# A change to a kernel

A Trainium2 kernel in raw Bass. Each change is traced through the code before it is run; then its result is given, and at the end why.

## The inputs

From the reference program:

~~~python
D_MODEL = 1024
BATCH = 1
SEQ = 256
DEPTH = 2
HEAD_DIM = 64
A_HEADS = D_MODEL // (4 * HEAD_DIM)
B_HEADS = D_MODEL // (2 * HEAD_DIM)
C_HEADS = D_MODEL // HEAD_DIM
A_QK = A_HEADS * 2 * HEAD_DIM
A_VW = A_HEADS * 2 * HEAD_DIM
B_W = B_HEADS * HEAD_DIM
C_W = C_HEADS * HEAD_DIM
EVEN_SPLITS = (A_QK, 2 * A_QK, 2 * A_QK + A_VW, 2 * A_QK + A_VW + B_W,
               2 * A_QK + A_VW + 2 * B_W, 2 * A_QK + A_VW + 3 * B_W)
EVEN_IN = 2 * A_QK + A_VW + 3 * B_W + B_HEADS
EVEN_OUT = A_VW + B_W
N_GROUPS = 4
N_EXPERTS = 8
TOP_K = 2
D_EXPERT = D_MODEL // 2
ROPE_THETA = 10000.0
Q_BLOCK = 128
RMS_EPS = 1e-6
FORGET_BIAS = 3.0
MAX_POS_OFFSET = 1024
kernel_name = 'hybrid_diff_fox_stickbreak_hmoe'
_drawn_inputs = setup_inputs
def setup_inputs(seed: int = 0) -> dict:
    key = jax.random.key(seed)
    ks = jax.random.split(key, 32)
    f32 = jnp.float32
    def nrm(k, shape, s):
        return jax.random.normal(k, shape, f32) * s
    n_even = (DEPTH + 1) // 2
    n_odd = DEPTH // 2
    D = D_MODEL
    positions = (jnp.arange(SEQ, dtype=jnp.int32)[None, :]
                 + jax.random.randint(ks[2], (BATCH, 1), 0, MAX_POS_OFFSET, dtype=jnp.int32))
    return {
        'x': nrm(ks[0], (BATCH, SEQ, D), 1.0),
        'c': nrm(ks[1], (BATCH, D), 1.0),
        'positions': positions,
        'mod_w': nrm(ks[3], (DEPTH, D, 6 * D), 0.5 * D ** -0.5),
        'mod_b': nrm(ks[4], (DEPTH, 6 * D), 0.02),
        'norm1_g': 1.0 + nrm(ks[5], (DEPTH, D), 0.02),
        'norm2_g': 1.0 + nrm(ks[6], (DEPTH, D), 0.02),
        'ev_w_in': nrm(ks[7], (n_even, D, EVEN_IN), D ** -0.5),
        'ev_b_f': FORGET_BIAS + nrm(ks[8], (n_even, B_HEADS), 0.5),
        'ev_qn_a': 1.0 + nrm(ks[9], (n_even, HEAD_DIM), 0.02),
        'ev_kn_a': 1.0 + nrm(ks[10], (n_even, HEAD_DIM), 0.02),
        'ev_lam': nrm(ks[11], (n_even, 4, HEAD_DIM), 0.1),
        'ev_subln_g': 1.0 + nrm(ks[12], (n_even, 2 * HEAD_DIM), 0.02),
        'ev_qn_b': 1.0 + nrm(ks[13], (n_even, HEAD_DIM), 0.02),
        'ev_kn_b': 1.0 + nrm(ks[14], (n_even, HEAD_DIM), 0.02),
        'ev_w_out': nrm(ks[15], (n_even, EVEN_OUT, D), EVEN_OUT ** -0.5),
        'od_w_in': nrm(ks[16], (n_odd, D, 3 * C_W), D ** -0.5),
        'od_w_out': nrm(ks[17], (n_odd, C_W, D), C_W ** -0.5),
        'moe_w_gr': nrm(ks[18], (DEPTH, D, N_GROUPS), D ** -0.5),
        'moe_b_gr': nrm(ks[19], (DEPTH, N_GROUPS), 0.01),
        'moe_w_er': nrm(ks[20], (DEPTH, N_GROUPS, D, N_EXPERTS), D ** -0.5),
        'moe_b_er': nrm(ks[21], (DEPTH, N_GROUPS, N_EXPERTS), 0.01),
        'moe_w1': nrm(ks[22], (DEPTH, N_GROUPS, N_EXPERTS, D, D_EXPERT), D ** -0.5),
        'moe_w3': nrm(ks[23], (DEPTH, N_GROUPS, N_EXPERTS, D, D_EXPERT), D ** -0.5),
        'moe_w2': nrm(ks[24], (DEPTH, N_GROUPS, N_EXPERTS, D_EXPERT, D), D_EXPERT ** -0.5),
    }
def setup_inputs(seed=0):
    import zlib
    import numpy as np
    out = dict(_drawn_inputs(seed))
    spreads = {}
    factors = {'norm1_g': 6.726,
     'norm2_g': 3.399,
     'ev_qn_a': 8.0,
     'ev_kn_a': 8.0,
     'ev_lam': 2.701,
     'ev_subln_g': 8.0,
     'ev_qn_b': 8.0,
     'ev_kn_b': 8.0,
     'moe_b_gr': 8.0,
     'moe_b_er': 6.251}
    for name, (base, spread) in spreads.items():
        noise = np.random.default_rng([zlib.crc32(name.encode()), seed]).standard_normal(out[name].shape)
        drawn = base * np.exp(spread * noise) if base else spread * noise
        out[name] = __import__('jax').numpy.asarray(drawn.astype(out[name].dtype))
    for name, factor in factors.items():
        out[name] = (out[name] * factor).astype(out[name].dtype)
    return out
~~~

## The kernel

This version passes the check below. Parts that the changes do not touch are left out, as marked.

~~~python
import math
from contextlib import ExitStack
import numpy as np
import concourse.bass as bass
from concourse import mybir
ALU = mybir.AluOpType
ACT = mybir.ActivationFunctionType
F32 = mybir.dt.float32
I32 = mybir.dt.int32
AX_X = mybir.AxisListType.X
P = 128
D = 1024
T = 256
TT = T // P
KC = D // P
DEPTH = 2
HD = 64
NHH = 16
GROUPS = 4
EXPERTS = 8
NE = GROUPS * EXPERTS
LOGITS = GROUPS + NE
FE = D // 2
FC = FE // P
# ... lines 25 to 27 left out
COL = 512
RING = 6
MOD_UNITS = 6 * D // COL
IN_UNITS = 6
# ... lines 32 to 43 stand in the diff
SCALE = HD ** -0.5
EPS = 1e-6
# ... lines 46 to 56 left out
    def link(self, ins):
        self.n += 1
        ins.then_inc(self.sem, 1)
        self.eng.wait_ge(self.sem, self.n + self.more)
class Machine:
    pass
def allocate(nc, ctx):
# ... lines 64 to 68 left out
    m.bank = [ctx.enter_context(nc.psum_tensor(f"bank{i}", [P, COL], F32)) for i in range(8)]
    m.ring = sb("ring", [P, RING, KC * COL])
    m.x = sb("x", [P, TT, D])
    m.h = sb("h", [P, TT, D])
    m.hT = sb("hT", [P, KC, T])
    m.mod = sb("mod", [P, 6, D])
    m.g_row = sb("g_row", [P, D])
# ... lines 76 to 82 stand in the diff
    m.hidT = m.region[:, 2 * D + FE:3 * D].rearrange("p (c s) -> p c s", c=FC)
    m.silu = m.region[:, 3 * D:3 * D + FE]
    m.sel = m.region[:, 3 * D + FE:3 * D + FE + TT * P].rearrange("p (t s) -> p t s", t=TT)
    m.sel_gate = m.region[:, 4 * D:4 * D + TT * P].rearrange("p (t s) -> p t s", t=TT)
    m.back = m.region[:, 4 * D + TT * P:4 * D + 2 * TT * P].rearrange("p (t s) -> p t s", t=TT)
    m.raw = [sb(f"raw{i}", [P, COL]) for i in range(2)]
# ... lines 89 to 95 stand in the diff
    m.c_act = sb("c_act", [P, KC])
    m.c_wide = sb("c_wide", [P, KC, 32])
    m.ident = sb("ident", [P, P])
# ... lines 99 to 116 left out
    m.sub_g = sb("sub_g", [P, 2 * HD])
# ... lines 118 to 127 left out
    m.sq_sum = sb("sq_sum", [P, 8])
    m.rstd = sb("rstd", [P, 8])
    m.low = sb("low", [P, NHH, TT])
    m.row_sum = sb("row_sum", [P, NHH, TT])
    m.row_inv = sb("row_inv", [P, NHH, TT])
# ... lines 133 to 146 left out
    m.ring_full = [sem(f"ring_full{i}") for i in range(RING)]
    m.ring_used = sem("ring_used")
    m.got = {n: sem(f"got_{n}") for n in ("x", "c", "small", "mod_b", "mod_b_gate2", "g_row", "router")}
    m.stored = sem("stored")
    m.dve_step = sem("dve_step")
    m.act_step = sem("act_step")
    m.pool_step = sem("pool_step")
    names = """consts rows_ready c_act_done c_ready mod_part_copied mod_sum mod_ready sq_done var_ready rstd_done h_ready hT_turned hT_copied
# ... lines 155 to 161 stand in the diff
    for l in range(DEPTH):
        for path in ("first", "more"):
# ... lines 164 to 166 left out
        for i in range(RING):
            m.moe[l, "more"][f"full{i}"] = sem(f"more_full{i}_{l}")
# ... lines 169 to 172 left out
def slot_of(unit):
    return unit % RING
# ... lines 175 to 181 left out
def expert_unit(m, a, l, quad, u):
    which, rest = divmod(u, 4)
    part, pair = divmod(rest, 2)
    w = a[("moe_w1", "moe_w3", "moe_w2")[which]][l]
    v = w.rearrange("g (s j) (p k) f -> (g s) p j (k f)", s=2, p=P)
    v = v[bass.ds(quad, 1), :, 2 * pair:2 * pair + 2, part * 2 * D:(part + 1) * 2 * D]
# ... lines 188 to 207 stand in the diff
        for u in range(DENSE_UNITS):
# ... lines 209 to 215 stand in the diff
                g = g0 + u
                sp.wait_ge(m.ring_used, g - RING + 1 + QUAD_UNITS * quad)
                sp.dma_start(slot_pair(m, slot_of(g)), expert_unit(m, a, l, quad, u)).then_inc(
                    m.ring_full[slot_of(g)], 16)
        s = m.moe[l, "more"]
        sp.wait_ge(m.s["over_ready"], l + 1)
        with sp.Fori(1, ROUNDS) as r:
            with sp.If(sp.value_load(m.over_i[0:1, bass.ds(r, 1)]) > 0):
                sp.wait_ge(m.ring_used, g0 + QUAD_UNITS * QUADS)
                with sp.Fori(0, QUADS) as quad:
                    n = (r - 1) * QUADS + quad
                    for u in range(QUAD_UNITS):
                        if u >= RING:
                            sp.wait_ge(s["used"], QUAD_UNITS * n + u - RING + 1)
                        sp.dma_start(slot_pair(m, u % RING), expert_unit(m, a, l, quad, u)).then_inc(
                            s[f"full{u % RING}"], 16)
                    sp.wait_ge(s["used"], QUAD_UNITS * (n + 1))
                    sp.sem_inc(s["quads"], 1)
    rows = out.rearrange("b (t p) d -> p (b t) d", p=P)
    for i in range(OUT_UNITS * TT):
        t, half = divmod(i, OUT_UNITS)
        cols = slice(half * COL, (half + 1) * COL)
# ... lines 238 to 244 stand in the diff
        return pool.affine_select(out=tile, in_=tile, compare_op=op, fill=fill, base=base,
                                  pattern=pattern, channel_multiplier=mult)
    pool.memset(m.ones[:, :], 1.0).then_inc(done, 1)
    pool.memset(m.zeros[:, :], 0.0).then_inc(done, 1)
# ... lines 249 to 259 left out
    for lo in (0, 2 * P):
# ... lines 261 to 278 left out
    for lo, base in ((0, -1), (P, P - 1), (2 * P, -1)):
        mask(m.carry[:, lo:lo + P], [[-1, P]], 1, ALU.is_gt, 0.0, base=base).then_inc(m.s["carry_ready"], 1)
    for hh in range(NHH):
# ... lines 282 to 321 left out
def program_tensor(pe, m):
    s, bank = m.s, m.bank
    def full(g):
        pe.wait_ge(m.ring_full[slot_of(g)], fills(g))
    def mod_products(l, j):
        g = l * LAYER_UNITS + MOD_AT[j]
        full(g)
        if j >= FIRST_MOD:
            pe.wait_ge(s["mod_ready"], MOD_UNITS * l + min(j, LATE_MOD))
        elif j >= 2:
            pe.wait_ge(s["mod_part_copied"], MOD_UNITS * l + j - 1)
        w = slot_wide(m, slot_of(g))
        for k in range(KC):
            q = 32 * (k % 4)
            last = pe.matmul(bank[mod_bank(j)][q:q + 32, :], m.c_wide[:, k, :], w[:, k, :],
                             start=(k < 4), stop=(k >= 4), skip_group_check=True, tile_position=(0, q))
        last.then_inc(m.ring_used, 1)
    def mod_sums(l, j):
        pe.wait_ge(s["mod_part_copied"], MOD_UNITS * l + j + 1)
        if 2 <= j < FIRST_MOD:
            pe.wait_ge(s["mod_ready"], MOD_UNITS * l + j - 1)
        pe.wait_ge(m.got["mod_b" if j < LATE_MOD else "mod_b_gate2"], 16 * (l + 1))
        b = bank[mod_sum_bank(j)]
        row, half = divmod(j, 2)
        pe.matmul(b[:, :], m.quarter[:, :], mod_part(m, j), start=True, stop=False)
        pe.matmul(b[:, :], m.ones[0:1, 0:P], m.mod[0:1, row, half * COL:(half + 1) * COL],
                  start=False, stop=True).then_inc(s["mod_sum"], 1)
    def turn_tokens(ready, turned, n):
        for t in range(TT):
            pe.wait_ge(ready, TT * n + t + 1)
            for k in range(KC):
                last = pe.transpose(bank[4 + 2 * t + k // 4][:, (k % 4) * P:(k % 4 + 1) * P],
                                    m.h[:, t, k:D:KC], m.ident[:, :])
            last.then_inc(turned, 1)
    def products(b, t, w, cols=COL):
        for k in range(KC):
            last = pe.matmul(bank[b][:, 0:cols], m.hT[:, k, t * P:(t + 1) * P], w[:, k, :],
                             start=(k == 0), stop=(k == KC - 1))
        return last
    def forget_gates():
        pe.wait_ge(m.got["small"], 16 * SMALL_LOADS)
        for t in range(TT):
            for k in range(KC):
                last = pe.matmul(bank[7][:, 8 * t:8 * t + 8], m.hT[:, k, t * P:(t + 1) * P], m.f_w[:, k, :],
                                 start=(k == 0), stop=(k == KC - 1))
        last.then_inc(s["f_out"], 1)
    def forget_sums():
        pe.wait_ge(s["f_ready"], 2)
        f0, f1 = m.log_f[:, 0, :], m.log_f[:, 1, :]
        pe.matmul(bank[7][:, 16:24], m.upper[:, :], f0, start=True, stop=True)
        pe.matmul(bank[7][:, 24:32], m.ones[:, 0:P], f0, start=True, stop=False)
        pe.matmul(bank[7][:, 24:32], m.upper[:, :], f1, start=False, stop=True)
        f0, f1 = m.log_f2[:, 0, :], m.log_f2[:, 1, :]
# ... lines 375 to 427 stand in the diff
                pe.wait_ge(s["rows_ready"], 2)
        if hh >= 2:
            pe.wait_ge(s["sc_moved"] if l == 0 else s["sb_arg"], hh - 1)
        for t, lo, n in ((0, 0, P), (1, P, T)):
            q = m.qk[64 * half:64 * half + 64, a, c, t * P:(t + 1) * P]
            k = m.qk[64 * half:64 * half + 64, a + 1, c, 0:n]
            last = pe.matmul(b[:, lo:lo + n], q, k, start=True, stop=not fox, skip_group_check=True)
            if fox:
                last = pe.matmul(b[:, lo:lo + n], m.head_row[64 * half:64 * half + 64, hh - 8, :],
                                 m.cum_k[64 * half:64 * half + 64, 0:n],
                                 start=False, stop=True, skip_group_check=True)
        last.then_inc(s["scored"], 1)
# ... lines 440 to 445 stand in the diff
    def mix_values(l, w, n):
        pe.wait_ge(s["pT_copied"], n + 1)
        if l == 0 and w < 4:
            out, wide = w * 2 * HD, 2 * HD
# ... lines 450 to 466 stand in the diff
                n = 12 * l + w
                if l == 1:
                    pe.wait_ge(s["sb_masked"], w + 1)
# ... lines 470 to 472 left out
                    pe.wait_ge(s["prob_done"], 2 * (hh + 1))
                turn_weights(l, w, m.pr[0 if l == 0 and w < 4 else hh % 2], n)
# ... lines 475 to 493 stand in the diff
            pe.wait_ge(s["hT_copied"], 2 * TT * (2 * l + 1) + 2 * (t + 1))
            b = bank[0][0:LOGITS, t * P:(t + 1) * P]
            for k in range(KC):
                pe.matmul(b, m.r_w[:, l, k, :], m.hT[:, k, t * P:(t + 1) * P], start=(k == 0), stop=False)
            last = pe.matmul(b, m.r_b[0:1, l, :], m.ones[0:1, 0:P], start=False, stop=True)
        last.then_inc(s["routed"], 1)
        mod_sums(l, LATE_MOD)
        pe.wait_ge(s["logits_copied"], l + 1)
        for t in range(TT):
            last = pe.transpose(bank[0][:, T + LOGITS * t:T + LOGITS * (t + 1)], m.tmp[0:LOGITS, t * P:(t + 1) * P],
# ... lines 504 to 515 left out
    def quad_of_experts(e, n, slots, landed, used):
        pe.wait_ge(e["sel_made"], 4 * n + 4)
        for k in range(KC):
            for t in range(TT):
                last = pe.matmul(bank[2 + k // 4][:, (k % 4) * P:(k % 4 + 1) * P], m.h[:, t, k:D:KC],
# ... lines 521 to 523 left out
        for which in range(2):
# ... lines 525 to 560 left out
        for half in range(2):
# ... lines 562 to 564 left out
    def experts(l):
        g0 = l * LAYER_UNITS + DENSE_UNITS
# ... lines 567 to 586 left out
    for l in range(DEPTH):
        for j in range(FIRST_MOD):
            mod_products(l, j)
            if 0 < j < FIRST_MOD - 1:
                mod_sums(l, j - 1)
            if j >= FIRST_MOD - 2:
# ... lines 593 to 619 stand in the diff
    if l == 1:
        return hh
    return hh - 4 if hh >= 8 else hh // 2 if hh % 2 else None
def wait_item(eng, m, done, count, g, t):
    if t == 0:
        eng.wait_ge(done, count + 1)
    else:
        eng.wait_ge(m.ring_used, g + 1)
def program_scalar(act, m, a):
    s, bank = m.s, m.bank
# ... lines 630 to 632 left out
    def inverse_root(x, out):
        chain.link(fn(out, x, ACT.Ln))
        return fn(out, out, ACT.Exp, scale=-0.5)
# ... lines 636 to 648 left out
    def copy_turned(turned, n, copied):
        for t in range(TT):
            act.wait_ge(turned, TT * n + t + 1)
            for i in range(2):
                act.copy(m.hT[:, 4 * i:4 * i + 4, t * P:(t + 1) * P],
                         bank[4 + 2 * t + i][:, :].rearrange("p (k t) -> p k t", k=4)).then_inc(copied, 1)
    def mod_result(l, j):
        act.wait_ge(s["mod_sum"], MOD_UNITS * l + j + 1)
# ... lines 657 to 696 stand in the diff
            return
        n = 12 * l + w
        act.wait_ge(s["p_turned"], n + 1)
        if w >= 2:
            act.wait_ge(s["pv_done"], n - 1)
        act.copy(m.pT[w % 2][:, :], bank[2][:, 0:ATT]).then_inc(s["pT_copied"], 1)
    def attend_even():
        for step in range(NHH + LAG[0]):
            if step < NHH:
                act.wait_ge(s["sc_ready"], step + 1)
                if step >= 2:
                    if step <= 9 and step % 2:
# ... lines 709 to 713 left out
                for t, lo, n in ((0, 0, P), (1, P, T)):
# ... lines 715 to 726 stand in the diff
                b = step % 2
                act.wait_ge(s["scored"], NHH + step + 1)
                if step >= 2:
                    act.wait_ge(s["sb_arg"], step - 1)
                chain.link(fn(m.sc[b][:, :], bank[b][:, 0:ATT], ACT.Abs, scale=SCALE))
                chain.link(fn(m.sc[b][:, :], m.sc[b][:, :], ACT.Exp, scale=-1.0))
                fn(m.sc[b][:, :], m.sc[b][:, :], ACT.Ln, bias=1.0).then_inc(s["sb_soft"], 1)
            hh = step - 1
            if 0 <= hh < NHH:
                act.wait_ge(s["sb_arg"], hh + 1)
# ... lines 737 to 749 stand in the diff
        mod_result(l, LATE_MOD)
# ... lines 751 to 774 left out
    for l in range(DEPTH):
# ... lines 776 to 784 left out
        if l == 0:
            act.wait_ge(s["ang_ready"], 2)
            fn(m.sin[:, :, :], m.ang[:, 0], ACT.Sin).then_inc(s["trig_done"], 1)
            fn(m.cos[:, :, :], m.ang[:, 1], ACT.Sin).then_inc(s["trig_done"], 1)
# ... lines 789 to 802 stand in the diff
        copy_turned(s["hT_turned"], 2 * l + 1, s["hT_copied"])
# ... lines 804 to 810 left out
def wide(ap, n):
    return ap.unsqueeze(2).to_broadcast([*ap.shape, n])
def each(ap, n):
    return ap.unsqueeze(1).to_broadcast([ap.shape[0], n, ap.shape[1]])
def program_vector(dve, m):
    s, bank = m.s, m.bank
    chain = Chain(dve, m.dve_step)
    link = chain.link
    tt, ts, stt = dve.tensor_tensor, dve.tensor_scalar, dve.scalar_tensor_tensor
# ... lines 820 to 837 left out
    def copy_mod_part(l, j):
        dve.wait_ge(m.ring_used, l * LAYER_UNITS + MOD_AT[j] + 1)
        if j >= 2:
            dve.wait_ge(s["mod_sum"], MOD_UNITS * l + j - 1)
        dve.tensor_copy(mod_part(m, j), bank[mod_bank(j)][:, :]).then_inc(s["mod_part_copied"], 1)
# ... lines 843 to 856 left out
    def modulate(l, half):
        dve.wait_ge(s["mod_ready"], MOD_UNITS * l + OUT_UNITS + half + 1)
        cols = slice(half * COL, (half + 1) * COL)
        for t in range(TT):
            h = m.h[:, t, cols]
            link(stt(h, m.mod[:, 1, cols], 1.0, h, ALU.add, ALU.mult))
            ins = tt(h, h, m.mod[:, 0, cols], ALU.add)
# ... lines 864 to 867 left out
    def scale_weights(l):
        scale = m.mod[:, 4, :]
        dve.wait_ge(s["mod_ready"], MOD_UNITS * l + LATE_MOD)
        dve.wait_ge(m.got["g_row"], 16 * (2 * l + 2))
        stt(scale, scale, 1.0, m.g_row[:, :], ALU.add, ALU.mult).then_inc(s["g_used"], 1)
        dve.wait_ge(s["g_used"], 2 * l + 2)
# ... lines 874 to 877 left out
    def heads(ap, n):
        return ap.rearrange("p (h e) -> p h e", h=n)
    def forget():
# ... lines 881 to 888 left out
        for lo in (0, 64):
            dve.tensor_copy(m.log_f2[:, :, lo:lo + 8], m.log_f[:, :, :]).then_inc(s["f_ready"], 1)
    def forget_sums():
        dve.wait_ge(s["cum_done"], 1)
        ts(m.cum_q[:, :, :], heads(bank[7][:, 16:32], 2), 1.0 / SCALE, None, ALU.mult).then_inc(s["cum_copied"], 1)
        ts(m.cum_k, bank[7][:, P:P + T], -1.0 / SCALE, None, ALU.mult).then_inc(s["cum_copied"], 1)
    def norm_qk(i):
        raw, t, which = m.raw[i % 2], i % TT, i // TT
        tmp, out = m.tmp, m.normed[i % 2]
        dve.wait_ge(s["proj_copied"], i + 1)
        link(tt(tmp[:, :], raw[:, :], raw[:, :], ALU.mult))
        link(dve.tensor_reduce(m.sq_sum[:, :], heads(tmp[:, :], 8), AX_X, ALU.add))
        ts(m.sq_sum[:, :], m.sq_sum[:, :], 1.0 / HD, EPS, ALU.mult, ALU.add).then_inc(s["var8_ready"], 1)
        dve.wait_ge(s["rstd8_done"], i + 1)
        link(tt(heads(tmp[:, :], 8), heads(raw[:, :], 8), wide(m.rstd[:, :], HD), ALU.mult))
        if i >= 2:
            dve.wait_ge(s["qk_turned"], i - 1)
        g = each(m.head_g[:, which, :], 8)
        if which >= 2:
            tt(heads(out[:, :], 8), heads(tmp[:, :], 8), g, ALU.mult).then_inc(s["qk_normed"], 1)
            dve.wait_ge(s["qk_normed"], i + 1)
            return
        link(tt(heads(raw[:, :], 8), heads(tmp[:, :], 8), g, ALU.mult))
        if i == 0:
            dve.wait_ge(s["trig_done"], 2)
        x1, x2 = (heads(raw[:, :], 8)[:, :, lo:lo + 32] for lo in (0, 32))
        a, b = (heads(tmp[:, :], 8)[:, :, lo:lo + 32] for lo in (0, 32))
        c, d = (heads(m.tmp2[:, :], 8)[:, :, lo:lo + 32] for lo in (0, 32))
        y1, y2 = (heads(out[:, :], 8)[:, :, lo:lo + 32] for lo in (0, 32))
        cos, sin = each(m.cos[:, t, :], 8), each(m.sin[:, t, :], 8)
        tt(a, x1, cos, ALU.mult).then_inc(chain.sem, 1)
        tt(b, x2, sin, ALU.mult).then_inc(chain.sem, 1)
        tt(c, x2, cos, ALU.mult).then_inc(chain.sem, 1)
        chain.n += 3
        link(tt(d, x1, sin, ALU.mult))
        link(tt(y1, a, b, ALU.subtract))
        tt(y2, c, d, ALU.add).then_inc(s["qk_normed"], 1)
        dve.wait_ge(s["qk_normed"], i + 1)
    def soften(hh):
        sc, b = m.sc[hh % 2], bank[hh % 2]
# ... lines 929 to 944 left out
    def subtract_parts(w):
        hh = 2 * w + 1
# ... lines 947 to 949 left out
        for t, lo, n in ((0, 0, P), (1, P, T)):
            p0, p1 = m.pr[0][:, lo:lo + n], m.pr[1][:, lo:lo + n]
            link(ts(p1, p1, m.row_inv[:, hh, t:t + 1], None, ALU.mult))
            stt(p0, p0, m.row_inv[:, hh - 1, t:t + 1], p1, ALU.mult, ALU.add).then_inc(s["w_ready"], 1)
# ... lines 954 to 981 stand in the diff
    def norm_heads():
        dve.wait_ge(s["rstd8_done"], 9)
        keep = 1.0 - (0.8 - 0.6 * math.exp(-0.3 * 0))
        link(ts(m.rstd[:, :], m.rstd[:, :], keep, None, ALU.mult))
# ... lines 986 to 991 stand in the diff
        keep, kept = keep[:, 0:ATT], kept[:, 0:ATT]
        dve.wait_ge(s["sb_soft"], hh + 1)
# ... lines 994 to 997 left out
        if hh >= 2:
            dve.wait_ge(s["sb_exp"], hh - 1)
        stt(arg, z, SCALE, kept, ALU.mult, ALU.add).then_inc(s["sb_arg"], 1)
        dve.wait_ge(s["sb_arg"], hh + 1)
    def attend_odd():
# ... lines 1003 to 1026 stand in the diff
        cols = slice(half * COL, (half + 1) * COL)
        link(tt(m.tmp[:, :], bank[b][:, :], m.mod[:, row, cols], ALU.mult))
        ins = tt(m.x[:, t, cols], m.x[:, t, cols], m.tmp[:, :], ALU.add)
        if half == OUT_UNITS - 1:
            ins.then_inc(s["x_added"], 1)
        else:
            link(ins)
# ... lines 1034 to 1038 left out
    def route(l):
# ... lines 1040 to 1045 left out
        tmp = rt[:, 0]
# ... lines 1047 to 1118 left out
    def experts(l):
# ... lines 1120 to 1128 left out
        for i in range(OUT_UNITS * TT):
            t, half = divmod(i, OUT_UNITS)
            cols = slice(half * COL, (half + 1) * COL)
# ... lines 1132 to 1143 left out
    for l in range(DEPTH):
# ... lines 1145 to 1149 left out
        if l == 0:
            dve.wait_ge(m.got["small"], 16 * SMALL_LOADS)
# ... lines 1152 to 1163 stand in the diff
            copy_mod_part(l, j)
        route(l)
# ... lines 1166 to 1206 left out
~~~

## The check

Each version is built for the chip and then run in the instruction-level simulator with its race detector on. The run must end, and the outputs must be finite and agree with the reference within bounds. A version can fail by a data race, a semaphore race, a deadlock, NaN or inf, wrong values, a read of memory that it has not written, or a refusal by the build. The simulator fills memory that was never written with NaN and refuses most reads of bytes that still belong to an earlier tile.

## Change 1, to the kernel above

~~~diff
--- before.py
+++ after.py
@@ -32,12 +32,18 @@
 OUT_UNITS = D // COL
 DENSE_UNITS = MOD_UNITS + IN_UNITS + OUT_UNITS
 FIRST_MOD, LATE_MOD = 4, 10
-IN_AT = FIRST_MOD
-OUT_AT = LATE_MOD + IN_UNITS
-MOD_AT = [j if j < FIRST_MOD else j + IN_UNITS if j < LATE_MOD else j + IN_UNITS + OUT_UNITS
-          for j in range(MOD_UNITS)]
-O_NORM_AT = 12
+DENSE_ORDER = ([("mod", j) for j in range(FIRST_MOD)] +
+               [("in", 0), ("mod", 4), ("mod", 5), ("in", 1), ("mod", 6), ("mod", 7), ("in", 2), ("mod", 8),
+                ("mod", 9), ("in", 3), ("in", 4), ("in", 5), ("out", 0), ("out", 1), ("mod", 10), ("mod", 11)])
+MOD_AT = [DENSE_ORDER.index(("mod", j)) for j in range(MOD_UNITS)]
+IN_AT = [DENSE_ORDER.index(("in", u)) for u in range(IN_UNITS)]
+OUT_AT = [DENSE_ORDER.index(("out", u)) for u in range(OUT_UNITS)]
+EARLY_ITEMS = TT * IN_UNITS // 2
 LAG = (2, 3)
+O_SQUARE_AT = 11
+O_READY_AT = 12
+O_TURN_AT = 13
+O_OUT_AT = 14
 QUAD_UNITS = 12
 LAYER_UNITS = DENSE_UNITS + QUAD_UNITS * QUADS
 ATT = P + T
@@ -76,7 +82,7 @@
     m.region = sb("region", [P, 6 * D])
     m.qk = m.region[:, 0:4 * D].rearrange("p (a c t) -> p a c t", a=4, c=4)
     m.v = m.region[:, 4 * D:6 * D].rearrange("p (t n) -> p t n", t=TT)
-    m.mod_part = [m.hT[:, 2 * i:2 * i + 2, :].rearrange("p k t -> p (k t)") for i in range(2)]
+    m.mod_part = [m.mod[:, 1, i * COL:(i + 1) * COL] for i in range(2)]
     m.seated = m.region[:, 0:D].rearrange("p (k s) -> p k s", k=KC)
     m.y_seat = m.region[:, D:2 * D]
     m.hid = m.region[:, 2 * D:2 * D + FE]
@@ -89,7 +95,7 @@
     m.normed = [sb(f"normed{i}", [P, COL]) for i in range(2)]
     m.tmp = sb("tmp", [P, COL])
     m.tmp2 = sb("tmp2", [P, COL])
-    m.sc = [m.raw[i][:, 0:ATT] for i in range(2)]
+    m.sc = [m.mod[:, 0, i * COL:i * COL + ATT] for i in range(2)]
     m.pr = [sb(f"pr{i}", [P, ATT]) for i in range(2)]
     m.pT = [sb(f"pT{i}", [P, ATT]) for i in range(2)]
     m.c_col = sb("c_col", [P, KC])
@@ -155,7 +161,7 @@
         proj_done proj_copied var8_ready rstd8_done qk_normed qk_turned qk_copied f_out f_abs f_exp f_ln f_ready cum_done cum_copied
         ang_ready trig_done lam_ready lam_exp
         scored sc_moved sc_ready prob_done w_ready p_turned pT_copied pv_done o_ready o_normed oT_turned oT_copied
-        out_done x_added carry_ready sb_soft sb_arg sb_exp sb_masked
+        out_done out_moved x_added carry_ready sb_soft sb_arg sb_exp sb_masked
         routed logits_copied r_shift r_exp r_gap r_gap_exp sent_ready ranked over_ready g_used y_ready"""
     m.s = {n: sem(n) for n in names.split()}
     m.moe = {}
@@ -188,20 +194,22 @@
     return v.rearrange("a p j n -> (a p) j n")
 def slot_pair(m, slot):
     return m.ring[:, slot, :].rearrange("p (j n) -> p j n", j=2)
+def slot_tall(m, slot):
+    return m.ring[:, slot, :].rearrange("p (k n) -> p k n", k=4)
 def slot_wide(m, slot):
     return m.ring[:, slot, :].rearrange("p (k n) -> p k n", k=KC)
 def program_sync(sp, m, a, out):
     sp.dma_start(m.c_col[:, :], a["c"].rearrange("b (p k) -> (b p) k", k=KC)).then_inc(m.got["c"], 16)
     sp.wait_ge(m.got["c"], 16)
     def dense_source(l, u):
-        if u in MOD_AT:
-            w, n = a["mod_w"][l], MOD_AT.index(u)
-        elif u >= OUT_AT:
+        kind, n = DENSE_ORDER[u]
+        if kind == "out":
             w = (a["ev_w_out"] if l == 0 else a["od_w_out"])[0]
-            n = u - OUT_AT
+            return w.rearrange("(k p) n -> p k n", p=P)[:, 4 * n:4 * n + 4, :]
+        if kind == "mod":
+            w = a["mod_w"][l]
         else:
-            w = (a["ev_w_in"] if l == 0 else a["od_w_in"])[0]
-            n = IN_ORDER[l][u - IN_AT]
+            w, n = (a["ev_w_in"] if l == 0 else a["od_w_in"])[0], IN_ORDER[l][n]
         return w.rearrange("(p k) n -> p k n", k=KC)[:, :, n * COL:(n + 1) * COL]
     for l in range(DEPTH):
         g0 = l * LAYER_UNITS
@@ -209,7 +217,8 @@
             g = g0 + u
             if g >= RING:
                 sp.wait_ge(m.ring_used, g - RING + 1)
-            sp.dma_start(slot_wide(m, slot_of(g)), dense_source(l, u)).then_inc(m.ring_full[slot_of(g)], 16)
+            slot = slot_tall(m, slot_of(g)) if DENSE_ORDER[u][0] == "out" else slot_wide(m, slot_of(g))
+            sp.dma_start(slot, dense_source(l, u)).then_inc(m.ring_full[slot_of(g)], 16)
         g0 += DENSE_UNITS
         with sp.Fori(0, QUADS) as quad:
             for u in range(QUAD_UNITS):
@@ -238,7 +247,7 @@
         sp.wait_ge(m.s["y_ready"], i + 1)
         sp.dma_start(rows[:, t, cols], m.x[:, t, cols]).then_inc(m.stored, 16)
     sp.wait_ge(m.stored, 16 * OUT_UNITS * TT)
-IN_ORDER = [[0, 1, 3, 4, 2, 5], [0, 2, 1, 3, 4, 5]]
+IN_ORDER = [[0, 1, 2, 3, 4, 5], [0, 2, 4, 1, 3, 5]]
 def program_pool(pool, m):
     done, step = m.s["consts"], m.pool_step
     def mask(tile, pattern, mult, op, fill, base=0):
@@ -375,53 +384,58 @@
         pe.matmul(bank[7][:, 128:256], f0, m.upper[:, :], start=True, stop=True)
         pe.matmul(bank[7][:, 256:384], f0, m.ones[:, 0:P], start=True, stop=False)
         pe.matmul(bank[7][:, 256:384], f1, m.upper[:, :], start=False, stop=True).then_inc(s["cum_done"], 1)
-    def project_even():
-        g0 = IN_AT
-        items = TT * IN_UNITS
-        for i in range(items):
-            u, t = divmod(i, TT)
-            full(g0 + u)
-            if i >= 4:
-                pe.wait_ge(s["proj_copied"], i - 3)
-            products(i % 4, t, slot_wide(m, slot_of(g0 + u))).then_inc(
-                s["proj_done"] if t == 0 else m.ring_used, 1)
-            if i == 0:
+    def project_item(l, i):
+        u, half = divmod(i, 2)
+        g = l * LAYER_UNITS + IN_AT[u]
+        full(g)
+        done = TT * IN_UNITS * l
+        if i >= EARLY_ITEMS + 2:
+            pe.wait_ge(s["proj_copied"], done + i - 1)
+        elif i >= 4:
+            pe.wait_ge(s["proj_copied"], done + i - 3)
+        w = slot_wide(m, slot_of(g))
+        if l == 1 and u % 3 < 2:
+            for c in range(2):
+                lo = (2 * half + c) * P
+                for k in range(KC):
+                    last = pe.matmul(bank[proj_bank(i)][:, c * T:(c + 1) * T], w[:, k, lo:lo + P], m.hT[:, k, :],
+                                     start=(k == 0), stop=(k == KC - 1))
+        else:
+            last = products(proj_bank(i), half, w)
+        last.then_inc(s["proj_done"] if half == 0 else m.ring_used, 1)
+    def turn_qk(j):
+        pe.wait_ge(s["qk_normed"], j + 1)
+        if j >= 4:
+            pe.wait_ge(s["qk_copied"], j)
+        elif j >= 2:
+            pe.wait_ge(s["qk_copied"], j - 1)
+        for c in range(4):
+            last = pe.transpose(bank[turn_bank(j)][:, c * P:(c + 1) * P], m.normed[j % 2][:, c * P:(c + 1) * P],
+                                m.ident[:, :])
+        last.then_inc(s["qk_turned"], 1)
+    def project_early(l):
+        for i in range(EARLY_ITEMS):
+            project_item(l, i)
+            if l == 0 and i == 0:
                 forget_gates()
-            if i == 6:
+            if i >= 2:
+                mod_sums(l, FIRST_MOD + i - 2)
+                if l == 0:
+                    turn_qk(i - 2)
+            if l == 0 and i == 4:
                 forget_sums()
-            if 2 <= i < 10:
-                j = i - 2
-                pe.wait_ge(s["qk_normed"], j + 1)
-                if j >= 2:
-                    pe.wait_ge(s["qk_copied"], j - 1)
-                for c in range(4):
-                    last = pe.transpose(bank[5 + j % 2][:, c * P:(c + 1) * P],
-                                        m.normed[j % 2][:, c * P:(c + 1) * P], m.ident[:, :])
-                last.then_inc(s["qk_turned"], 1)
-    def project_odd():
-        g0 = LAYER_UNITS + IN_AT
-        base = TT * IN_UNITS
-        for i in range(TT * IN_UNITS):
-            u, half = divmod(i, 2)
-            full(g0 + u)
-            if i >= 4:
-                pe.wait_ge(s["proj_copied"], base + i - 3)
-            w = slot_wide(m, slot_of(g0 + u))
-            if u < 4:
-                for c in range(2):
-                    lo = (2 * half + c) * P
-                    for k in range(KC):
-                        last = pe.matmul(bank[i % 4][:, c * T:(c + 1) * T], w[:, k, lo:lo + P], m.hT[:, k, :],
-                                         start=(k == 0), stop=(k == KC - 1))
-            else:
-                last = products(i % 4, half, w)
-            last.then_inc(s["proj_done"] if half == 0 else m.ring_used, 1)
+            if i >= 1:
+                mod_products(l, FIRST_MOD + i - 1)
     def scores(l, hh):
         half, c, a = hh % 2, hh % 8 // 2, 2 * (hh // 8)
         b = bank[hh % 2]
         fox = l == 0 and hh >= 8
         if hh == 0:
-            pe.wait_ge(s["proj_copied"], TT * IN_UNITS * (l + 1))
+            pe.wait_ge(s["proj_copied"], TT * IN_UNITS * l + EARLY_ITEMS)
+            if l == 0:
+                pe.wait_ge(s["qk_copied"], 4)
+        if hh == 8:
+            pe.wait_ge(s["proj_copied"], TT * IN_UNITS * l + EARLY_ITEMS + 4)
             if l == 0:
                 pe.wait_ge(s["qk_copied"], 8)
                 pe.wait_ge(s["cum_copied"], 2)
@@ -440,6 +454,8 @@
     def turn_weights(l, w, src, n):
         if w >= 1:
             pe.wait_ge(s["pT_copied"], n)
+        else:
+            pe.wait_ge(s["mod_ready"], MOD_UNITS * l + LATE_MOD)
         for i in range(3):
             last = pe.transpose(bank[2][:, i * P:(i + 1) * P], src[:, i * P:(i + 1) * P], m.ident[:, :])
         last.then_inc(s["p_turned"], 1)
@@ -450,17 +466,51 @@
         else:
             out, wide = ((w - 4) * HD + COL if l == 0 else w * HD), HD
         half, lo = divmod(out, COL)
+        if l == 0 and w == 0:
+            pe.wait_ge(s["cum_copied"], 2)
+        if half == 1 and lo == 0:
+            pe.wait_ge(s["proj_copied"], TT * IN_UNITS * (l + 1))
         pT = m.pT[w % 2]
-        o0, o1 = (bank[4 + 2 * half + t][:, lo:lo + wide] for t in range(TT))
+        o0, o1 = (bank[o_bank(half, t)][:, lo:lo + wide] for t in range(TT))
         v0, v1 = (m.v[:, t, out:out + wide] for t in range(TT))
         pe.matmul(o0, pT[:, 0:P], v0, start=True, stop=True, skip_group_check=True)
         pe.matmul(o1, pT[:, P:2 * P], v0, start=True, stop=False, skip_group_check=True)
         pe.matmul(o1, pT[:, 2 * P:3 * P], v1, start=False, stop=True, skip_group_check=True).then_inc(
             s["pv_done"], 1)
+    def turn_half(l, half):
+        for t in range(TT):
+            pe.wait_ge(s["o_ready"], 2 * TT * l + TT * half + t + 1)
+            o = m.normed[t][:, :] if l == 0 and half == 0 else m.h[:, t, half * COL:(half + 1) * COL]
+            for c in range(4):
+                last = pe.transpose(bank[o_bank(half, t)][:, c * P:(c + 1) * P], o[:, c * P:(c + 1) * P],
+                                    m.ident[:, :])
+            last.then_inc(s["oT_turned"], 1)
+    def project_out(l, half, i):
+        t, u = divmod(i, OUT_UNITS)
+        g = l * LAYER_UNITS + OUT_AT[half]
+        full(g)
+        pe.wait_ge(s["oT_copied"], 2 * TT * l + TT * half + (TT if i else 1))
+        if half == 0 and i >= 2:
+            pe.wait_ge(s["out_moved"], 8 * l + i - 1)
+        if half == 1 and i < 2:
+            pe.wait_ge(s["out_moved"], 8 * l + 3 + i)
+        w = slot_tall(m, slot_of(g))
+        for k in range(4):
+            last = pe.matmul(bank[out_bank(half, i)][:, :], m.hT[:, 4 * half + k, t * P:(t + 1) * P],
+                             w[:, k, u * COL:(u + 1) * COL], start=(k == 0), stop=(k == 3))
+        last.then_inc(s["out_done"] if i < 3 else m.ring_used, 1)
     def attend(l):
         for step in range(NHH + LAG[l] + 1):
             if step < NHH:
                 scores(l, step)
+            if step < EARLY_ITEMS:
+                project_item(l, EARLY_ITEMS + step)
+                if step < 2:
+                    mod_sums(l, LATE_MOD - 2 + step)
+                if step == 0:
+                    mod_products(l, LATE_MOD - 1)
+                if l == 0 and step >= 2:
+                    turn_qk(step + 2)
             hh = step - LAG[l]
             w = weights_of(l, hh)
             if w is not None:
@@ -475,19 +525,13 @@
             w = weights_of(l, hh - 1)
             if w is not None:
                 mix_values(l, w, 12 * l + w)
-            j, phase = between(step)
-            if phase == 0:
-                mod_products(l, j)
-            if phase == 1:
-                mod_sums(l, j)
-    def project_out(l):
-        g0 = l * LAYER_UNITS + OUT_AT
-        pe.wait_ge(s["oT_copied"], 2 * TT * (l + 1))
-        for t in range(TT):
-            for u in range(OUT_UNITS):
-                full(g0 + u)
-                products(out_bank(u, t), t, slot_wide(m, slot_of(g0 + u))).then_inc(
-                    s["out_done"] if t == 0 else m.ring_used, 1)
+            if step == O_TURN_AT:
+                turn_half(l, 0)
+            if O_OUT_AT <= step < O_OUT_AT + 4:
+                project_out(l, 0, step - O_OUT_AT)
+        turn_half(l, 1)
+        for i in range(4):
+            project_out(l, 1, i)
     def route(l):
         pe.wait_ge(m.got["router"], 16 * ROUTER_LOADS)
         for t in range(TT):
@@ -593,27 +637,27 @@
                 mod_sums(l, j)
         turn_tokens(s["h_ready"], s["hT_turned"], 2 * l)
         pe.wait_ge(s["hT_copied"], 2 * TT * (2 * l + 1))
-        (project_even if l == 0 else project_odd)()
+        project_early(l)
         attend(l)
-        turn_tokens(s["o_ready"], s["oT_turned"], l)
-        project_out(l)
-        pe.wait_ge(s["x_added"], TT * 2 * l + 1)
         for j in range(LATE_MOD, MOD_UNITS):
             mod_products(l, j)
         turn_tokens(s["h_ready"], s["hT_turned"], 2 * l + 1)
         route(l)
         experts(l)
-def out_bank(u, t):
-    return 2 * (1 - t) + u
+def proj_bank(i):
+    return (0, 1, 3, 4)[i % 4] if i < EARLY_ITEMS else 3 + i % 2
+def turn_bank(j):
+    return 5 + j % 2 if j < 4 else 5
+def o_bank(half, t):
+    return 6 + t if half == 0 else 4 + t
+def out_bank(half, i):
+    return 6 + i % 2 if half == 0 or i < 2 else i - 2
 def mod_bank(j):
-    return j % 2 if j < FIRST_MOD else 2 if j == MOD_UNITS - 1 else 3
+    return j % 2 if j < FIRST_MOD else 3 if j == LATE_MOD else 2
 def mod_sum_bank(j):
     return 2 + j % 2 if j < FIRST_MOD else mod_bank(j)
 def mod_part(m, j):
     return m.mod_part[j % 2] if FIRST_MOD <= j < LATE_MOD else m.raw[j % 2][:, :]
-def between(step):
-    i, phase = divmod(step, 3)
-    return (FIRST_MOD + i, phase) if FIRST_MOD + i < LATE_MOD else (None, None)
 def weights_of(l, hh):
     if not 0 <= hh < NHH:
         return None
@@ -657,40 +701,46 @@
         row, half = divmod(j, 2)
         act.copy(m.mod[:, row, half * COL:(half + 1) * COL], bank[mod_sum_bank(j)][:, :]).then_inc(
             s["mod_ready"], 1)
-    def project_even():
-        for i in range(TT * IN_UNITS):
-            u, t = divmod(i, TT)
-            wait_item(act, m, s["proj_done"], u, IN_AT + u, t)
-            if i < 8:
-                if i >= 2:
-                    act.wait_ge(s["qk_normed"], i - 1)
-                act.copy(m.raw[i % 2][:, :], bank[i % 4][:, :]).then_inc(s["proj_copied"], 1)
-            else:
-                lo = (u - 4) * COL
-                act.copy(m.v[:, t, lo:lo + COL], bank[i % 4][:, :]).then_inc(s["proj_copied"], 1)
-            if i == 0:
+    def copy_item(l, i):
+        u, half = divmod(i, 2)
+        wait_item(act, m, s["proj_done"], IN_UNITS * l + u, l * LAYER_UNITS + IN_AT[u], half)
+        b, group = bank[proj_bank(i)], u // 3
+        if u % 3 == 2:
+            act.copy(m.v[:, half, group * COL:(group + 1) * COL], b[:, :]).then_inc(s["proj_copied"], 1)
+        elif l == 0:
+            j = 4 * group + i % EARLY_ITEMS
+            if j >= 2:
+                act.wait_ge(s["qk_normed"], j - 1)
+            act.copy(m.raw[j % 2][:, :], b[:, :]).then_inc(s["proj_copied"], 1)
+        else:
+            out = m.qk[:, 2 * group + u % 3, 2 * half:2 * half + 2, :]
+            act.copy(out, b[:, :].rearrange("p (c t) -> p c t", c=2)).then_inc(s["proj_copied"], 1)
+    def root8(n):
+        act.wait_ge(s["var8_ready"], n + 1)
+        inverse_root(m.sq_sum[:, :], m.rstd[:, :]).then_inc(s["rstd8_done"], 1)
+    def copy_qk(j):
+        act.wait_ge(s["qk_turned"], j + 1)
+        t = j % 2
+        act.copy(m.qk[:, j // 2, :, t * P:(t + 1) * P],
+                 bank[turn_bank(j)][:, :].rearrange("p (c t) -> p c t", c=4)).then_inc(s["qk_copied"], 1)
+    def project_early(l):
+        for i in range(EARLY_ITEMS):
+            copy_item(l, i)
+            if l == 0 and i == 0:
                 act.wait_ge(s["f_abs"], 1)
                 chain.link(fn(m.f_t[:, 1], m.f_t[:, 1], ACT.Exp, scale=-1.0))
                 fn(m.f_t[:, 1], m.f_t[:, 1], ACT.Ln, bias=1.0).then_inc(s["f_ln"], 1)
-            if i < 8:
-                act.wait_ge(s["var8_ready"], i + 1)
-                inverse_root(m.sq_sum[:, :], m.rstd[:, :]).then_inc(s["rstd8_done"], 1)
-            if 1 <= i <= 8:
-                j = i - 1
-                act.wait_ge(s["qk_turned"], j + 1)
-                t = j % 2
-                act.copy(m.qk[:, j // 2, :, t * P:(t + 1) * P],
-                         bank[5 + j % 2][:, :].rearrange("p (c t) -> p c t", c=4)).then_inc(s["qk_copied"], 1)
-    def project_odd():
-        for i in range(TT * IN_UNITS):
-            u, half = divmod(i, 2)
-            wait_item(act, m, s["proj_done"], IN_UNITS + u, LAYER_UNITS + IN_AT + u, half)
-            if u < 4:
-                out = m.qk[:, u, 2 * half:2 * half + 2, :]
-                act.copy(out, bank[i % 4][:, :].rearrange("p (c t) -> p c t", c=2)).then_inc(s["proj_copied"], 1)
-            else:
-                lo = (u - 4) * COL
-                act.copy(m.v[:, half, lo:lo + COL], bank[i % 4][:, :]).then_inc(s["proj_copied"], 1)
+            if i >= 2:
+                mod_result(l, FIRST_MOD + i - 2)
+                if l == 0:
+                    copy_qk(i - 2)
+            if l == 0 and i < 4:
+                root8(i)
+    def copy_turned_half(l, half):
+        for t in range(TT):
+            act.wait_ge(s["oT_turned"], 2 * TT * l + TT * half + t + 1)
+            act.copy(m.hT[:, 4 * half:4 * half + 4, t * P:(t + 1) * P],
+                     bank[o_bank(half, t)][:, :].rearrange("p (k t) -> p k t", k=4)).then_inc(s["oT_copied"], 1)
     def copy_weights(l, step):
         w = weights_of(l, step - LAG[l])
         if w is None:
@@ -715,12 +765,19 @@
                     fn(m.pr[step % 2][:, lo:lo + n], m.sc[step % 2][:, lo:lo + n], ACT.Exp, scale=SCALE,
                        bias=m.low[:, step, t:t + 1], accum_out=m.row_sum[:, step, t:t + 1]).then_inc(
                         s["prob_done"], 1)
+            if step < EARLY_ITEMS:
+                if 1 <= step <= 4:
+                    root8(step + 3)
+                copy_item(0, EARLY_ITEMS + step)
+                if step < 2:
+                    mod_result(0, LATE_MOD - 2 + step)
+                else:
+                    copy_qk(step + 2)
             copy_weights(0, step)
-            if step == O_NORM_AT + 1:
-                norm_heads()
-            j, phase = between(step)
-            if phase == 2:
-                mod_result(0, j)
+            if step == O_SQUARE_AT:
+                root8(8)
+            if step == O_TURN_AT:
+                copy_turned_half(0, 0)
     def attend_odd():
         for step in range(NHH + LAG[1]):
             if step < NHH:
@@ -737,13 +794,13 @@
                 if hh >= 2:
                     act.wait_ge(s["p_turned"], 12 + hh - 1)
                 fn(m.pr[hh % 2][:, :], m.normed[hh % 2][:, 0:ATT], ACT.Exp).then_inc(s["sb_exp"], 1)
+            if step < EARLY_ITEMS:
+                copy_item(1, EARLY_ITEMS + step)
+                if step < 2:
+                    mod_result(1, LATE_MOD - 2 + step)
             copy_weights(1, step)
-            j, phase = between(step)
-            if phase == 2:
-                mod_result(1, j)
-    def norm_heads():
-        act.wait_ge(s["var8_ready"], 9)
-        inverse_root(m.sq_sum[:, :], m.rstd[:, :]).then_inc(s["rstd8_done"], 1)
+            if step == O_TURN_AT:
+                copy_turned_half(1, 0)
     def route(l):
         act.wait_ge(s["r_shift"], l + 1)
         fn(m.rt[:, 1, :, 0:GROUPS], m.rt[:, 1, :, 0:GROUPS], ACT.Exp).then_inc(s["r_exp"], 1)
@@ -789,14 +846,14 @@
             act.preload_act_table_set(EXP_AND_LN)
             act.wait_ge(s["lam_ready"], 1)
             fn(m.lam_s[:, 2:4], m.lam_s[:, 0:2], ACT.Exp).then_inc(s["lam_exp"], 1)
-            project_even()
+            project_early(0)
             load_mod_b(act, m, a, 0, False)
             router_loads(act, m, a)
             attend_even()
         else:
-            project_odd()
+            project_early(1)
             attend_odd()
-        copy_turned(s["oT_turned"], l, s["oT_copied"])
+        copy_turned_half(l, 1)
         norm(2 * l + 1)
         if l + 1 < DEPTH:
             load_g(2 * l + 2)
@@ -954,28 +1011,29 @@
     def attend_even():
         for step in range(NHH):
             soften(step)
+            if step == 0:
+                copy_mod_part(0, LATE_MOD - 1)
             if step >= 2 and step % 2 == 0 and step <= 8:
                 subtract_parts(step // 2 - 1)
-            if step == O_NORM_AT:
+            if 1 <= step <= 4:
+                norm_qk(step + 3)
+            if step == O_SQUARE_AT:
                 square_heads()
-            if step == O_NORM_AT + 2:
+            if step == O_READY_AT:
                 norm_heads()
-            j, phase = between(step)
-            if phase == 1:
-                copy_mod_part(0, j)
-        copy_mod_part(0, LATE_MOD - 1)
+        scale_weights(0)
+        add_first_half(0)
         dve.wait_ge(s["prob_done"], 2 * NHH)
         link(dve.reciprocal(m.row_inv[:, 8:16, :], m.row_sum[:, 8:16, :]))
         dve.wait_ge(s["pv_done"], 12)
         for t in range(TT):
-            link(tt(heads(m.h[:, t, 0:COL], 4), heads(m.normed[t][:, :], 4), each(m.sub_g[:, :], 4), ALU.mult))
-            tt(heads(m.h[:, t, COL:D], 8), heads(bank[6 + t][:, :], 8), wide(m.row_inv[:, 8:16, t], HD),
+            tt(heads(m.h[:, t, COL:D], 8), heads(bank[o_bank(1, t)][:, :], 8), wide(m.row_inv[:, 8:16, t], HD),
                ALU.mult).then_inc(s["o_ready"], 1)
     def square_heads():
         dve.wait_ge(s["pv_done"], 4)
         for t in range(TT):
             o = m.normed[t][:, :]
-            link(dve.tensor_copy(o, bank[4 + t][:, :]))
+            link(dve.tensor_copy(o, bank[o_bank(0, t)][:, :]))
             link(tt(m.tmp[:, :], o, o, ALU.mult))
             link(dve.tensor_reduce(m.sq_sum[:, 4 * t:4 * t + 4], heads(m.tmp[:, :], 4), AX_X, ALU.add))
         ts(m.sq_sum[:, :], m.sq_sum[:, :], 1.0 / (2 * HD), EPS, ALU.mult, ALU.add).then_inc(s["var8_ready"], 1)
@@ -986,6 +1044,7 @@
         for t in range(TT):
             o = heads(m.normed[t][:, :], 4)
             link(tt(o, o, wide(m.rstd[:, 4 * t:4 * t + 4], 2 * HD), ALU.mult))
+            tt(o, o, each(m.sub_g[:, :], 4), ALU.mult).then_inc(s["o_ready"], 1)
     def break_stick(hh):
         b = hh % 2
         z, sp, arg, keep, kept = bank[b][:, 0:ATT], m.sc[b][:, :], m.normed[b][:, 0:ATT], m.tmp, m.tmp2
@@ -1003,24 +1062,41 @@
         dve.wait_ge(s["carry_ready"], 3)
         for step in range(NHH):
             break_stick(step)
-            j, phase = between(step)
-            if phase == 1:
-                copy_mod_part(1, j)
-        copy_mod_part(1, LATE_MOD - 1)
-        dve.wait_ge(s["pv_done"], 12 + NHH)
-        for half in range(2):
-            for t in range(TT):
-                if half == 1:
-                    dve.tensor_copy(m.h[:, t, COL:D], bank[6 + t][:, :]).then_inc(s["o_ready"], 1)
-                else:
-                    link(dve.tensor_copy(m.h[:, t, 0:COL], bank[4 + t][:, :]))
+            if step == 0:
+                copy_mod_part(1, LATE_MOD - 1)
+            if step == O_READY_AT:
+                copy_out(0)
+        scale_weights(1)
+        add_first_half(1)
+        copy_out(1)
+    def copy_out(half):
+        dve.wait_ge(s["pv_done"], 12 + 8 * (half + 1))
+        for t in range(TT):
+            dve.tensor_copy(m.h[:, t, half * COL:(half + 1) * COL], bank[o_bank(half, t)][:, :]).then_inc(
+                s["o_ready"], 1)
+    def wait_out(l, half, i):
+        if i < 3:
+            dve.wait_ge(s["out_done"], 6 * l + 3 * half + i + 1)
+        else:
+            dve.wait_ge(m.ring_used, l * LAYER_UNITS + OUT_AT[half] + 1)
+    def add_out(l, half, i):
+        t, u = divmod(i, OUT_UNITS)
+        cols = slice(u * COL, (u + 1) * COL)
+        wait_out(l, half, i)
+        tt(m.tmp[:, :], bank[out_bank(half, i)][:, :], m.mod[:, 2, cols], ALU.mult).then_inc(s["out_moved"], 1)
+        dve.wait_ge(s["out_moved"], 8 * l + 4 * half + i + 1)
+        ins = tt(m.x[:, t, cols], m.x[:, t, cols], m.tmp[:, :], ALU.add)
+        if half == 1 and u == OUT_UNITS - 1:
+            ins.then_inc(s["x_added"], 1)
+        else:
+            link(ins)
+    def add_first_half(l):
+        for i in range(4):
+            add_out(l, 0, i)
     def add_attention(l):
-        g0 = l * LAYER_UNITS + OUT_AT
-        scale_weights(l)
         for t in range(TT):
             for u in range(OUT_UNITS):
-                wait_item(dve, m, s["out_done"], OUT_UNITS * l + u, g0 + u, t)
-                add_x(t, u, out_bank(u, t), 2)
+                add_out(l, 1, OUT_UNITS * t + u)
             dve.wait_ge(s["x_added"], TT * 2 * l + t + 1)
             norm_tile(l, t)
     def add_x(t, half, b, row):
@@ -1152,12 +1228,17 @@
             angles()
             lambdas()
             forget()
-            for i in range(8):
+            for i in range(4):
                 norm_qk(i)
-                if i == 5:
-                    forget_sums()
+                if i >= 1:
+                    copy_mod_part(0, FIRST_MOD + i - 1)
+            copy_mod_part(0, FIRST_MOD + 3)
+            forget_sums()
+            copy_mod_part(0, FIRST_MOD + 4)
             attend_even()
         else:
+            for i in range(5):
+                copy_mod_part(1, FIRST_MOD + i)
             attend_odd()
         add_attention(l)
         for j in range(LATE_MOD, MOD_UNITS):
~~~

### Trace

1. Hunks in order:
- Constants: `DENSE_ORDER` interleaves mod, in and out units. `IN_AT` and `OUT_AT` become lists, and `EARLY_ITEMS` = 2*6//2 = 6.
- `m.mod_part` moves from `hT` to `m.mod` row 1. `m.sc` moves from `raw` to `m.mod` row 0.
- New semaphore `out_moved`.
- Sync engine: `slot_tall`, a new `dense_source`, a new `IN_ORDER`.
- PE: `project_item`, `turn_qk`, `project_early`, `turn_half`, `project_out` in two halves, and new waits in `scores`, `turn_weights` and `mix_values`.
- Bank maps: `proj_bank`, `turn_bank`, `o_bank`, `out_bank`, `mod_bank`.
- ACT: `copy_item`, `root8`, `copy_qk`, `copy_turned_half`, with six items moved into attention.
- DVE: `norm_qk(4..7)` moved into `attend_even`, plus `copy_out`, `add_out` and `add_first_half`.

2. Does PE free ring slots in the order of `DENSE_ORDER`? `project_early` gives in0 (item 1), mod4, mod5, in1 (item 3), mod6, mod7, in2 (item 5), mod8. In `attend`, step 0 gives mod9, step 1 in3, step 3 in4, step 5 in5. Then out0 comes at step 17 (i=3), out1, mod10 and mod11. The list reads the same, so each `ring_used` threshold names the unit it should.

3. Are the projection columns right? For layer 0, units 0 to 5 are qA, kA, vA, qB, kB, vB. `u % 3 == 2` sends 2 and 5 to `m.v` halves 0 and 1. Otherwise `j = 4 * group + i % 6`: items 0-3 give 0-3, and items 6-9 give 4-7. For layer 1, `[0, 2, 4, 1, 3, 5]` gives q0, k0, v0, q1, k1, v1 and `2 * group + u % 3` gives 0, 1, 2, 3. These match the old places.

4. Projection banks: items 0-5 use 0,1,3,4,0,1; items 6-11 use 3,4,3,4,3,4. Item 4 waits `proj_copied` >= 1 (item 0 out of bank 0). Item 6 waits 3 (item 2 out of bank 3). Item 8 waits 7 (item 6), and item 11 waits 10 (item 9). `scores(0)` waits 6, which frees banks 0 and 1.

5. Bank 2 carries mod 4-9 and then weight transposes. `mod_products(5)` waits `mod_ready` >= 5, the copy of sum 4. `mod_sums(5)` waits for `mod_part_copied` 6. `turn_weights` with w=0 waits `mod_ready` >= 12l+10. That closes bank 2.

6. Are rows 0 and 1 of `m.mod` dead when reused? Their readers are `mod_sums` 0-3 and `modulate`. `copy_mod_part(4)` waits on mod product 4, which PE issues after the `hT_copied` wait, itself behind `h_ready`. `m.sc` is written later still. Row 1 halves are recycled under `mod_sum` >= j-1. No overlap is visible within the layer; the next layer's bias loads are left out.

7. Who orders `raw` in layer 0? ACT writes it: `act.copy(m.raw[j % 2][:, :], b[:, :]).then_inc(s["proj_copied"], 1)`; `proj_copied` rises once for every item, v items included. DVE reads it in `norm_qk(i)`, which the diff does not alter: `dve.wait_ge(s["proj_copied"], i + 1)`, then `raw * raw`. For i=0..3 item and index agree. For i=4 the data is item 6, whose copy makes the count 7, while the wait asks for 5. For i=5 it is item 7, count 8, against a wait of 6. For i=6 and 7 the counts are 9 and 10, against 7 and 8. Items 4 and 5 (v) alone satisfy the first two waits.

8. Does another path cover i=4? DVE step 0 runs `copy_mod_part(0, 9)`, which waits for PE product 9. That product waits `mod_ready` >= 9, the ACT copy `mod_result(0, 8)`. ACT issues it after `copy_item(0, 6)` in step 0, and the ScalarE queue is strict FIFO. Each is an ACT copy, the later one carrying its own completion increment. So `norm_qk(4)` at DVE step 1 is indirectly behind item 6.

9. Does a path cover i=5? ACT step 1 is: wait `sc_ready` 2, two Exps (`prob_done` 3, 4), `root8(4)` (`rstd8_done` 5), `copy_item(0, 7)` into `raw[1]`, `mod_result(0, 9)`. DVE after the start of `norm_qk(4)`: it waits `rstd8_done` 5 (before item 7's copy) and `qk_turned` 3 (early). Step 2 is then `soften(2)`, `subtract_parts(0)`, `norm_qk(5)`.
- `soften(2)` needs scores 2. PE gives them after its own item 7 products and after `sc_moved` >= 1, neither of which follows the ACT copy.
- `subtract_parts(0)` consumes probabilities of heads 0 and 1, at most `prob_done` 4, again before the copy.
- `pT_copied` has no increment yet, since `weights_of(0, -1)` is None at ACT step 1.
- `mod_ready` 10 would do, yet printed DVE code asks for it only in `scale_weights(0)`, after all 16 heads.

The unseen lines of `soften` cannot usefully wait for `prob_done` 5 or more, because ACT needs DVE's head 2 for that.

10. So the ACT write of `raw[1]` for item 7 and DVE's read in `norm_qk(5)` have no edge between them. The copy's own wait, `qk_normed` >= 4, only protects the previous contents. If the copy lost, DVE would square k-head data of j=3. In likely timing it wins, but the detector has no edge. j=6 at step 3 asks for count 7 where 9 is needed.

11. Deadlock? PE step 2 `turn_qk(4)` needs `norm_qk(4)` at DVE step 1, `root8(4)` at ACT step 1 and scores 1 from PE step 1: acyclic. PE step 5 `turn_qk(7)` needs DVE step 4. PE step 16 `project_out` i=2 needs `out_moved` 1, after DVE's `soften(15)`, which needs scores of step 15. No cycle in the printed lines.

12. Output half: `slot_tall` rows `(k p)` with `4 * n + k` match the contiguous 128-column transposes in `turn_half`. Banks 6 and 7 are reused after `oT_copied`. Half 1's i=0 waits `out_moved` 3 and i=1 waits 4, the last reads of banks 6 and 7. Its items i=2,3 use banks 0 and 1, where scores have ended. Values look right.

13. Weighing: the bank, ring and column changes hold. The stale `i + 1` threshold on `proj_copied` leaves `raw[1]` written by ACT and read by DVE unordered on every schedule, from `norm_qk(5)` on. No earlier certain fault appears. The forecast is a data race reported in layer 0's attention; wrong values would be the lesser outcome.

Verdict before the run: it fails with a data race (chance of passing: 7 in 100).

### Result

The version failed with a data race.

~~~text
RaceCondition: Single-core race (core 0)
READ(raw1) without proper synchronization with prior op WRITE(raw1) which is Activation instruction #79, but this READ is only synchronized with Activation instructions through #78.
Prior Instruction I-2786 : ACT TensorCopy wait:S[qk_normed]>=4 out=[dt.float32@raw1_set:[[512, 128], [1, 512]]] in=[dt.float32@bank4_set:[[512, 128], [1, 512]]]  update:S[proj_copied]++1
Current Instruction I-3621 : DVE TensorTensor wait:S[proj_copied]>=6 out=[dt.float32@tmp_set:[[512, 128], [1, 512]]] in=[dt.float32@raw1_set:[[512, 128], [1, 512]], dt.float32@raw1_set:[[512, 128], [1, 512]]] op=AluOpType.mult  update:S[dve_step]++1
~~~

## Trying a fix

Steps 7, 9 and 10 hold. ACT I-2786 copies bank 4 into `raw1`: item 7, raising `proj_copied` to 8. DVE I-3621 is `norm_qk(5)`, waiting for only 6. Indices 4 to 7 need 7 to 10, hence `i + 3`; indices 0 to 3 keep `i + 1`.

~~~diff
--- before.py
+++ after.py
@@ -953,5 +953,5 @@
         raw, t, which = m.raw[i % 2], i % TT, i // TT
         tmp, out = m.tmp, m.normed[i % 2]
-        dve.wait_ge(s["proj_copied"], i + 1)
+        dve.wait_ge(s["proj_copied"], i + 1 if i < 4 else i + 3)
         link(tt(tmp[:, :], raw[:, :], raw[:, :], ALU.mult))
         link(dve.tensor_reduce(m.sq_sum[:, :], heads(tmp[:, :], 8), AX_X, ALU.add))
~~~

Each `norm_qk` now waits for the copy of its own item. The new waits should close no cycle: `norm_qk(5)` at DVE step 2 needs ACT step 1, whose `root8(4)` needs only `norm_qk(4)`, and the later three repeat this pattern. The remaining risk is a fault this one hid, in left-out lines: the next layer's bias load against `m.sc` in `m.mod`, or the load of `g_row` against the earlier `scale_weights`. Chance of passing: 71 in 100.

The patched version deadlocked.

~~~text
DeadlockException: Deadlock detected!
simulate(): machine quiescent with 24 timeline(s) still parked — deadlock:
  core 0 I-2791: parked on DeviceAcquire { device: Engine { engine: Activation, component: WAIT_STAGE }, role: OTHER, parts: DeviceParts { mask: 65535, mode: 0 } }
  core 0 I-2791: parked on SemWait { wait: SyncWait { sync_type: semaphore, id: 154, ant_name: Some("p_turned"), wait_mode: sem_ge_imm, wait_value: Some(1), wait_reg: None }, receive_overhead_ns: 8 }
  core 0 I-2792: parked on DeviceAcquire { device: Engine { engine: Activation, component: WAIT_STAGE }, role: OTHER, parts: DeviceParts { mask: 65535, mode: 0 } }
  core 0 I-2794: parked on DeviceAcquire { device: Engine { engine: Activation, component: WAIT_STAGE }, role: OTHER, parts: DeviceParts { mask: 65535, mode: 0 } }
[cut]
~~~

### A second try, on top of the first

The race is gone; a deadlock that it hid shows, and step 11 missed it. The cut message parks ACT I-2791 on `p_turned` >= 1. That is likely the wait, in left-out lines of `attend_even`, before head 2's Exp overwrites `pr[0]`. It needs `turn_weights` w=0 at PE step 3, which change 1 placed behind `turn_qk(5)`. `turn_qk(5)` needs `norm_qk(5)` and so `root8(5)`, and also `qk_copied` 5 from `copy_qk(4)`. ACT issues both after that Exp in step 2: a cycle. `turn_qk(7)` at PE step 5 repeats it against w=1. This repair raises `p_turned` first. Moving `root8` alone leaves the `qk_copied` edge, so `turn_qk` moves behind `turn_weights` and `mix_values` of its step, for all four steps.

~~~diff
--- before.py
+++ after.py
@@ -510,6 +510,4 @@
                 if step == 0:
                     mod_products(l, LATE_MOD - 1)
-                if l == 0 and step >= 2:
-                    turn_qk(step + 2)
             hh = step - LAG[l]
             w = weights_of(l, hh)
@@ -526,4 +524,6 @@
             if w is not None:
                 mix_values(l, w, 12 * l + w)
+            if l == 0 and 2 <= step < EARLY_ITEMS:
+                turn_qk(step + 2)
             if step == O_TURN_AT:
                 turn_half(l, 0)
~~~

At PE step 3 `turn_weights` needs only `subtract_parts(0)`, which DVE issues before `norm_qk(5)`, and `mod_ready` 10 from ACT step 1. So ACT step 2 goes on and `turn_qk(5)` finds its counts. Step 5 goes the same way. `mix_values` w=0 at step 4 needs ACT step 3, itself free. `turn_qk(7)` still precedes `scores(8)` and the reuse of bank 5. What remains is a hidden fault in left-out loads of `m.mod` or `g_row`. Chance of passing: 76 in 100.

The patched version passed the check.

The pass, together with the first try's run, confirms that neither fault remains in the simulator; the patched version was not run on a chip. The `turn_qk` move was not tested alone. It cures the cycle but gives up issuing the q/k transposes ahead of the weight transposes; at step 4 `turn_qk(6)` also follows `mix_values`, which the cure does not need. By the printed order, moving both `root8` and `copy_qk` ahead of ACT's Exps should also break the cycle; that was not run. The `pr[0]` wait was guessed from left-out lines. The first try wrote of "the later three" waits; only two, those of `norm_qk(6)` and `norm_qk(7)`, follow the wait of `norm_qk(5)`.

## Why change 1 failed

By the message and the code, a read must be ordered after its own write, and `norm_qk(5)`'s wait for 6 on `proj_copied` does not reach item 7's copy. Before the change `IN_ORDER` `[0, 1, 3, 4, 2, 5]` made the first eight items exactly the eight that are normed, so `i + 1` was right.

The second rule: an in-order engine must not put work that waits for another engine's later work ahead of the increment that lets that engine go on. Before the change every `norm_qk`, its root and its transposes ended in the projection phase, ahead of the first head, so no head's wait stood between them. The run shows the parked wait; the cycle rests on the printed order and on the likely place of that wait.

A chip could be harmed: the engines run independently and synchronize only through semaphores, so DVE could square stale `raw[1]`. Whether the read would really come first was not run.

The trace in hindsight. The forecast of the data race was right. Step 7 found the stale threshold, and steps 8 to 10 decided which pair comes first. Step 9 rests partly on left-out lines of `soften` and `subtract_parts`; the message settles that they give no edge to the item 7 copy. "In likely timing it wins" in step 10 is a guess.

Step 11 was wrong to find no cycle. Its path for `turn_qk(4)`, through `root8(4)`, holds. It left out `turn_qk(5)`, and it followed `turn_qk(7)` back to DVE but not on to the order inside ACT's step, where the root and the q/k copy that it needs come after the head's Exps. The printed lines show that order, but the `p_turned` wait lies in left-out ones. The first try's forecast stopped at the same point. The patched version passed, so step 12's banks and layouts held in that run.

To carry over. When a change reorders the items that share one counting semaphore, recompute every waiter's threshold from the new position of its item, including waiters in functions that the diff leaves alone. When it moves work into another loop, also follow each wait through the order of work inside every engine's step, buffer-reuse waits included.
